# A change to a kernel

A Trainium2 kernel in Tile for eight cores. Each change is traced through the code before it is run; then its result is given, and at the end why.

## The inputs

From the reference program:

~~~python
D_MODEL = 1024
BATCH = 1
SEQ = 512
DEPTH = 1
N_MEM = 256
EPS = 1e-6
MLSTM_HEADS = 4
MLSTM_HEAD_DIM = D_MODEL // MLSTM_HEADS
MLSTM_DIM = MLSTM_HEADS * MLSTM_HEAD_DIM
MLSTM_CHUNK = 128
CONV_WIDTH = 4
SGU_GROUPS = 8
SGU_GROUP_DIM = D_MODEL // SGU_GROUPS
SGU_DIM = SGU_GROUPS * SGU_GROUP_DIM
SGU_CHUNK = 128
N_BRANCH = 2
IN_WIDTHS = (2 * MLSTM_DIM, MLSTM_DIM, MLSTM_DIM, MLSTM_HEADS, MLSTM_HEADS, SGU_DIM, SGU_DIM, N_BRANCH * D_MODEL)
IN_DIM = sum(IN_WIDTHS)
SPLIT_POINTS = tuple(int(s) for s in np.cumsum(IN_WIDTHS)[:-1])
XATTN_HEADS = 4
XATTN_HEAD_DIM = D_MODEL // XATTN_HEADS
XATTN_DIM = XATTN_HEADS * XATTN_HEAD_DIM
MOE_GROUPS = 4
EXPERTS_PER_GROUP = 8
N_EXPERTS = MOE_GROUPS * EXPERTS_PER_GROUP
MOE_TOPK = 2
EXPERT_FF = D_MODEL // 2
MOE_BLOCK = 128
kernel_name = 'hybrid_mlstm_sgu_xattn_hmoe'
~~~

The reference program's inputs, by name, type and shape, before any split over the cores:

~~~text
x: bfloat16 [1, 512, 1024]
mem: bfloat16 [1, 256, 1024]
norm_mix_g: bfloat16 [1, 1024]
w_in: bfloat16 [1, 1024, 8200]
b_gate: bfloat16 [1, 2048]
b_if: bfloat16 [1, 8]
conv_w: bfloat16 [1, 4, 2048]
conv_b: bfloat16 [1, 2048]
mh_norm_g: bfloat16 [1, 1024]
sgu_norm_g: bfloat16 [1, 1024]
w_s: bfloat16 [1, 8, 128, 128]
b_s: bfloat16 [1, 8, 128]
w_out: bfloat16 [1, 1024, 1024]
norm_x_g: bfloat16 [1, 1024]
norm_mem_g: bfloat16 [1, 1024]
w_xq: bfloat16 [1, 1024, 1024]
w_xkv: bfloat16 [1, 1024, 2048]
w_xo: bfloat16 [1, 1024, 1024]
norm_moe_g: bfloat16 [1, 1024]
w_rg: bfloat16 [1, 1024, 4]
b_rg: bfloat16 [1, 4]
w_re: bfloat16 [1, 1024, 32]
b_re: bfloat16 [1, 32]
w1: bfloat16 [1, 32, 1024, 512]
w3: bfloat16 [1, 32, 1024, 512]
w2: bfloat16 [1, 32, 512, 1024]
norm_f_g: bfloat16 [1024]
~~~

## The kernel

This version passes the check below. Parts that the changes do not touch are left out, as marked.

~~~python
import concourse.bass as bass
from concourse import mybir
f32 = mybir.dt.float32
f32r = mybir.dt.float32r
bf16 = mybir.dt.bfloat16
f16 = mybir.dt.float16
AF = mybir.ActivationFunctionType
ALU = mybir.AluOpType
AX = mybir.AxisListType
EPS = 1e-6
P8 = ("core_a", "core_b", "hbm")
GROUPS = [list(range(8))]
CAP = 64
def input_shard_spec():
    return {
        "w_s": (None, P8, None, None),
        "b_s": (None, P8, None),
        "mh_norm_g": (None, P8),
        "sgu_norm_g": (None, P8),
    }
def kernel(tc, ins, outs):
    nc = tc.nc
    V, S, T, G, D = nc.vector, nc.scalar, nc.tensor, nc.gpsimd, nc.sync
# ... lines 24 to 32 left out
    with es:
        cp = es.enter_context(tc.tile_pool(name="cp", bufs=1))
        wp = es.enter_context(tc.tile_pool(name="wp", bufs=13))
        sp = es.enter_context(tc.tile_pool(name="sp", bufs=1))
        tp = es.enter_context(tc.tile_pool(name="tp", bufs=8))
        pm = es.enter_context(tc.tile_pool(name="pm", bufs=4, space=bass.MemoryType.PSUM))
        pt = es.enter_context(tc.tile_pool(name="pt", bufs=2, space=bass.MemoryType.PSUM))
        psm = es.enter_context(tc.tile_pool(name="psm", bufs=2, space=bass.MemoryType.PSUM))
        def W8(shape, dt, name):
            return wp.tile(shape, dt, name=name, tag="W8")
        def W4(shape, dt, name):
            return wp.tile(shape, dt, name=name, tag="W4", bufs=5)
        def W2(shape, dt, name):
            return wp.tile(shape, dt, name=name, tag="W2", bufs=8)
        def t512(dt=f32, name="t512", shape=None):
            return tp.tile(shape or [128, 512], dt, name=name, tag="t512")
        def mm512(name="mm", shape=None):
            return pm.tile(shape or [128, 512], f32, name=name, tag="mm")
        def trp(shape, dt, name="tr"):
            return pt.tile(shape, dt, name=name, tag="tr")
        def smp(shape, name="smp"):
            return psm.tile(shape, f32, name=name, tag="sm")
        from concourse.masks import make_identity
        id32 = cp.tile([128, 128], f32, name="id32")
        make_identity(nc, id32[:])
        id16 = cp.tile([128, 128], bf16, name="id16")
        make_identity(nc, id16[:])
        id16h = cp.tile([128, 128], f16, name="id16h")
        V.tensor_copy(id16h[:], id32[:])
        ones32 = cp.tile([128, 128], f32, name="ones32")
        V.memset(ones32[:], 1.0)
        mhalf = cp.tile([128, 4], f32, name="mhalf")
        V.memset(mhalf[:], -0.5)
        tri32 = cp.tile([128, 128], f32, name="tri32")
        G.affine_select(tri32[:], ones32[:], pattern=[[1, 128]], compare_op=ALU.is_ge, fill=0.0, base=0, channel_multiplier=-1)
        pair32 = cp.tile([128, 128], f32, name="pair32")
# ... lines 69 to 71 left out
        tri64 = cp.tile([128, 128], bf16, name="tri64")
        V.tensor_copy(tri64[:], tri32[:])
        V.memset(tri64[0:64, 64:128], 0.0)
        one64 = cp.tile([128, 128], bf16, name="one64")
# ... lines 76 to 78 left out
        iot = cp.tile([128, 256], bf16, name="iot")
        G.iota(iot[:], pattern=[[1, 256]], base=1, channel_multiplier=0, allow_small_or_imprecise_dtypes=True)
        off = cp.tile([128, 4], f32, name="off")
        G.iota(off[:], pattern=[[CAP, 4]], base=0, channel_multiplier=0, allow_small_or_imprecise_dtypes=True)
        vE = cp.tile([128, 4, 129], f32, name="vE")
# ... lines 84 to 86 left out
        rows = cp.tile([48, 128], bf16, name="rows")
        cw = ins["conv_w"][0]
        wt = wp.tile([128, 8, 264], bf16, name="wt", tag="W4", bufs=5)
        wqk = W8([128, 8, 512], bf16, "wqk")
        memt = wp.tile([128, 2, 1024], bf16, name="memt", tag="W4", bufs=5)
        wkv = wp.tile([128, 2, 8, 128], bf16, name="wkv", tag="W4", bufs=5)
# ... lines 93 to 104 left out
        bif = cp.tile([128, 8], bf16, name="bif")
# ... lines 106 to 118 left out
        bsB = cp.tile([128, 128], bf16, name="bsB")
        D.dma_start(bsB[:], ins["b_s"][0, 0].partition_broadcast(128))
        ws = cp.tile([128, 128], bf16, name="ws")
        D.dma_start(ws[:], ins["w_s"][0, 0])
        xres = cp.tile([128, 512], bf16, name="xres")
        gx = cp.tile([128, 512], bf16, name="gx")
        gm = cp.tile([128, 512], bf16, name="gm")
        gf = cp.tile([128, 512], bf16, name="gf")
        for hf in range(2):
# ... lines 128 to 133 left out
        wr = cp.tile([128, 8, 36], bf16, name="wr")
        D.dma_start(wr[:, :, 0:4], ins["w_rg"][0].rearrange("(k p) c -> p k c", p=128))
        D.dma_start(wr[:, :, 4:36], ins["w_re"][0].rearrange("(k p) c -> p k c", p=128))
        br = cp.tile([128, 36], bf16, name="br")
        D.dma_start(br[:, 0:4], ins["b_rg"][0].partition_broadcast(128))
        D.dma_start(br[:, 4:36], ins["b_re"][0].partition_broadcast(128))
        def load_big(name):
            r = []
            src = ins[name][0].rearrange("(k p) c -> p k c", p=128)
            for q in range(2):
                t = W8([128, 4, 1024], bf16, f"{name}_{q}")
                D.dma_start(t[:], src[:, q * 4:q * 4 + 4, :])
                r.append(t)
            return lambda k: r[k // 4][:, k % 4, :]
        wrm = cp.tile([128, 512], bf16, name="wrm")
        V.memset(wrm[:], 0.0)
        def warm(n):
            ps = smp([128, 512], "warm")
            for _ in range(n):
                T.matmul(ps[:], lhsT=wrm[:, 0:128], rhs=wrm[:], start=True, stop=True)
        def rsqrt_mean(dst, ss, n, tmp):
            w = ss.shape[-1]
            V.tensor_scalar(tmp, ss, 1.0 / n, EPS, op0=ALU.mult, op1=ALU.add)
            G.tensor_tensor(dst, tmp, mhalf[:, 0:w], op=ALU.pow)
        def sumsq(acc, src, on_act, shape):
            junk = tp.tile(shape, bf16, name="junk", tag="junk", bufs=1)
            if on_act:
                S.activation(junk[:], src, AF.Square, accum_out=acc)
            else:
                V.scalar_tensor_tensor(junk[:], src, 1.0, src, op0=ALU.mult, op1=ALU.mult, accum_out=acc)
        def gain_T(src, n, cl, gcol, hi, lo, name):
            W = n * 128
            for k in range(8):
                ps = trp([128, 512], bf16, name + "T") if k % 2 else psm.tile([128, 512], bf16, name=name + "T", tag="sm")
                for j in range(n):
                    T.transpose(ps[:, j * 128:(j + 1) * 128], src[:, j, k * 128:(k + 1) * 128], id16[:])
                gc = cl[:, gcol + k:gcol + k + 1]
                S.activation(hi[:, k, :], ps[:, 0:W], AF.Copy, scale=gc)
                V.scalar_tensor_tensor(lo[:, k, :], ps[:, 0:W], gc, hi[:, k, :], op0=ALU.mult, op1=ALU.subtract)
        man = tc.manual_schedule(engines={mybir.EngineType.DVE, mybir.EngineType.Activation})
        with man:
            cols = cp.tile([128, 40], f32, name="cols")
# ... lines 176 to 181 left out
            cols2 = cp.tile([128, 40], f32, name="cols2")
            ssx = cp.tile([128, 4], f32, name="ssx")
            tmx = cp.tile([128, 4], f32, name="tmx")
            rsx = cp.tile([128, 4], f32, name="rsx")
# ... lines 186 to 188 left out
        def bcast_rows(dst, rs, n, name):
            ps = smp([128, n * 128], name + "p")
            for j in range(n):
                dg = tp.tile([128, 128], f32, name="diag", tag="diag", bufs=2)
                V.tensor_scalar(dg[:], id32[:], rs[:, j:j + 1], None, op0=ALU.mult)
                T.matmul(ps[:, j * 128:(j + 1) * 128], lhsT=ones32[:], rhs=dg[:], start=True, stop=True)
            S.copy(dst, ps[:])
        psA = [mm512(f"psA{j}") for j in range(4)]
        for c0, c1 in ((0, 128), (128, 264)):
# ... lines 198 to 202 left out
        rB = cp.tile([128, 512], f32, name="rB")
# ... lines 204 to 207 left out
        hb = cp.tile([128, 4], f32, name="hb")
# ... lines 209 to 211 left out
        gsv = cp.tile([128, 4, 128], f32, name="gsv")
        ssv = cp.tile([128, 4], f32, name="ssv")
        ifr = cp.tile([128, 4, 8], f32, name="ifr")
# ... lines 215 to 218 left out
        for j in range(4):
            sumsq(ssv[:, j:j + 1], gsv[:, j, :], False, [128, 128])
        def allgather(dst, src, pat="R p f -> S p R f"):
            with tc.collective(replica_groups=GROUPS, shared_outs=[dst], sems=1) as cc:
                (recv,) = cc.sems
                inc = cc.remote_dma_broadcast_einops(dst, src, remote_sem=recv, repeat=pat)
                cc.wait_inc(recv, inc, acquire=[dst])
        AG = dict(repeat="R p f -> S p R f")
        A2A = dict(rearrange="R p S f -> S p R f")
        def exchange(xs):
            with tc.collective(replica_groups=GROUPS, shared_outs=[x_[0] for x_ in xs], sems=len(xs)) as cc:
                sems = list(cc.sems)
                incs = [cc.remote_dma_broadcast_einops(d, s_, remote_sem=r, **kw) for (d, s_, kw), r in zip(xs, sems)]
                for (d, s_, kw), r, inc in zip(xs, sems, incs):
                    cc.wait_inc(r, inc, acquire=[d])
        def alltoall(dst, src, pat="R p S f -> S p R f"):
            with tc.collective(replica_groups=GROUPS, shared_outs=[dst], sems=1) as cc:
                (recv,) = cc.sems
                inc = cc.remote_dma_broadcast_einops(dst, src, remote_sem=recv, rearrange=pat)
                cc.wait_inc(recv, inc, acquire=[dst])
        ssvA = cp.tile([128, 8, 4], f32, name="ssvA")
        allgather(ssvA[:], ssv[:])
        ig = cp.tile([128, 4], f32, name="ig")
        fg = cp.tile([128, 4], f32, name="fg")
        V.tensor_copy(ig[:], ifr[:, :, bass.ds(hsel, 1)].rearrange("p j o -> p (j o)"))
        V.tensor_copy(fg[:], ifr[:, :, bass.ds(hsel + 4, 1)].rearrange("p j o -> p (j o)"))
        lf = cp.tile([128, 4], f32, name="lf")
        t0 = cp.tile([128, 4], f32, name="t0")
# ... lines 247 to 250 left out
        lfc = cp.tile([128, 4], f32, name="lfc")
# ... lines 252 to 255 left out
        def qk(c):
# ... lines 257 to 259 left out
            raw = tp.tile([128, 515], f32, name="raw", tag="raw", bufs=2)
# ... lines 261 to 270 left out
        gate_t = {}
        def proj(i):
            ps = mm512(f"psg{i}")
            for k in range(8):
# ... lines 275 to 291 left out
        Fc = cp.tile([128, 4], f32, name="Fc")
        V.tensor_copy(Fc[:], psF[:])
        ac = cp.tile([128, 4], f32, name="ac")
# ... lines 295 to 299 left out
        zrow = tp.tile([1, 512], f32, name="zrow", tag="raw", bufs=2)
        V.memset(zrow[:], 0.0)
        Mrow = tp.tile([1, 512], f32, name="Mrow", tag="raw", bufs=2)
        V.tensor_tensor_scan(Mrow[:], psr[0:1, :], zrow[:], 0.0, op0=ALU.max, op1=ALU.max)
        go = proj(1)
        ssm = cp.tile([128, 2], f32, name="ssm")
        rsm = cp.tile([128, 2], f32, name="rsm")
        tmm = cp.tile([128, 2], f32, name="tmm")
# ... lines 308 to 310 left out
        rBm = cp.tile([128, 256], f32, name="rBm")
# ... lines 312 to 315 left out
        MB = t512(f32, "MB")
# ... lines 317 to 320 left out
        enm = cp.tile([128, 4], f32, name="enm")
        V.tensor_tensor(enm[:], psm4[:], Fc[:], op=ALU.add)
        S.activation(enm[:], enm[:], AF.Exp, scale=-1.0)
        PT = []
        for j in range(4):
            W = 512 - 128 * j
            E = t512(f32, "E")
# ... lines 328 to 337 left out
        ssh = cp.tile([128, 4], f32, name="ssh")
        for i in range(4):
# ... lines 340 to 342 left out
            den = tp.tile([128, 1], f32, name="den", tag="den", bufs=4)
# ... lines 344 to 348 left out
        sshA = cp.tile([128, 8, 4], f32, name="sshA")
# ... lines 350 to 353 left out
        wsT = cp.tile([128, 128], f32, name="wsT")
        wsm = cp.tile([128, 128], bf16, name="wsm")
# ... lines 356 to 359 left out
        ssv2 = cp.tile([128, 4], f32, name="ssv2")
        V.tensor_reduce(ssv2[:], ssvA[:].rearrange("p r j -> p j r"), axis=AX.X, op=ALU.add)
        rsv = cp.tile([128, 4], f32, name="rsv")
        tmv = cp.tile([128, 4], f32, name="tmv")
        rsqrt_mean(rsv[:], ssv2[:], 1024, tmv[:])
        psmix = mm512("psmix")
        for j in range(4):
            vn = tp.tile([128, 128], f32, name="vn", tag="diag", bufs=2)
            V.tensor_scalar(vn[:], gsv[:, j, :], rsv[:, j:j + 1], None, op0=ALU.mult)
            T.matmul(psmix[:, j * 128:(j + 1) * 128], lhsT=vn[:], rhs=wsT[:], start=True, stop=True)
        bsh = cp.tile([128, 128], f32, name="bsh")
# ... lines 371 to 379 left out
        ssh2 = cp.tile([128, 4], f32, name="ssh2")
        V.tensor_tensor(ssh2[:].unsqueeze(1), sshA[:, bass.ds(hsel * 2, 1), :], sshA[:, bass.ds(hsel * 2 + 1, 1), :], op=ALU.add)
        rsh = cp.tile([128, 4], f32, name="rsh")
        tmh = cp.tile([128, 4], f32, name="tmh")
# ... lines 384 to 404 left out
        yrcv = cp.tile([128, 8, 2, 64], bf16, name="yrcv")
# ... lines 406 to 420 left out
        w1t, w3t, w2t = [], [], []
        def load_expert(e, after):
            for lst, nm, w, af in zip((w1t, w3t, w2t), ("w1", "w3", "w2"), (512, 512, 1024), after):
                t = W8([128, 4096 // w, w], bf16, f"{nm}_{e}")
                if af is not None:
                    G.tensor_copy(t[0:1, 0, 0:1], af)
                D.dma_start(t[:], ins[nm][0, bass.ds(pid + 8 * e, 1)].rearrange("o (k p) c -> p (o k) c", p=128))
                lst.append(t)
        load_expert(0, [None] * 3)
        load_expert(1, [yrcv[0:1, 0, 0, 0:1]] * 3)
        load_expert(2, [yrcv[0:1, 0, 0, 0:1]] * 3)
        def gemm_res(name, ident, res):
            ps = mm512(name)
            T.matmul(ps[:], lhsT=ident, rhs=res, start=True, stop=True)
            return ps
        def gemm_half(lhs, w, ps):
            for k in range(8):
                for l in range(2):
                    for hf in range(2):
                        T.matmul(ps[hf * 64:(hf + 1) * 64, :], lhsT=lhs[:, k, l, :], rhs=w(k)[:, hf * 512:(hf + 1) * 512],
                                 start=False, stop=True, skip_group_check=True)
            return ps
        def rms_pair(s1, name):
            pp = smp([128, 1], name + "p")
            T.matmul(pp[:], lhsT=pair32[:], rhs=s1[:], start=True, stop=True)
            r = cp.tile([128, 1], f32, name=name + "r")
            rsqrt_mean(r[:], pp[:], 1024, s1[:])
            return r
        def hilo_T(ps_in, gain, name, s1):
            o = W2([128, 2, 4, 2, 64], bf16, name)
            xs = []
            for q in range(2):
                xg = t512(f32, f"{name}g{q}", [128, 256])
                V.tensor_tensor(xg[:], ps_in[:, q * 256:(q + 1) * 256], gain[:, q * 256:(q + 1) * 256], op=ALU.mult)
                xs.append(xg)
            sumsq(s1[:], ps_in[:], True, [128, 512])
            for q in range(2):
                ps = trp([128, 512], f32, name + "T")
                for c in range(2):
                    T.transpose(ps[:, c * 128:(c + 1) * 128], xs[q][:, c * 128:(c + 1) * 128], id32[:])
                pv = ps[:, 0:256].rearrange("p (c h t) -> p h c t", c=2, h=2)
                S.copy(o[:, :, 2 * q:2 * q + 2, 0, :], pv)
                V.tensor_tensor(o[:, :, 2 * q:2 * q + 2, 1, :], pv, o[:, :, 2 * q:2 * q + 2, 0, :], op=ALU.subtract)
            return o[:].rearrange("p h c l t -> p (h c) l t"), xs
        pso = gemm_half(yrcv, wo, gemm_res("pso", id16[:], xres[:]))
        x1 = cp.tile([128, 512], f32, name="x1")
        with tc.manual_schedule(engines={mybir.EngineType.DVE, mybir.EngineType.Activation}):
            s1 = cp.tile([128, 1], f32, name="r1s")
            xqT, _ = hilo_T(pso, gx, "xqT", s1)
            r1 = rms_pair(s1, "r1")
            S.copy(x1[:], pso[:])
        nr1 = cp.tile([128, 2], f32, name="nr1")
        V.tensor_scalar(nr1[:, 0:1], r1[:], 1.0 / 16.0, None, op0=ALU.mult)
        V.tensor_scalar(nr1[:, 1:2], r1[:], -1.0 / 16.0, None, op0=ALU.mult)
        qx = [W2([128, 4, 64], f32, f"qx{g}") for g in range(2)]
        for g in range(2):
            psq = mm512(f"psq{g}", [128, 4, 128])
            for c in range(4):
                for k in range(8):
                    T.matmul(psq[:, c, :], lhsT=wxq(k)[:, (4 * g + c) * 128:(4 * g + c + 1) * 128], rhs=xqT[:, k].rearrange("p l t -> p (l t)"), start=(k == 0), stop=(k == 7))
            S.copy(qx[g][:], psq[:, :, 64:128])
            V.tensor_tensor(qx[g][:], psq[:, :, 0:64], qx[g][:], op=ALU.add)
        prT = []
        psx = gemm_res("psx", id32[:], x1[:])
        for hp in range(2):
            pss = mm512("pss")
            for dt_ in range(2):
                for hh in range(2):
                    R = 2 * (2 * hp + hh) + dt_
                    T.matmul(pss[hh * 64:(hh + 1) * 64, 0:256], lhsT=qx[hp][:, R % 4, :], rhs=kr[:, R, :], start=(dt_ == 0), stop=(dt_ == 1))
            mx = cp.tile([128, 2], f32, name=f"mx{hp}")
            V.tensor_reduce(mx[:, 0:1], pss[:, 0:256], axis=AX.X, op=ALU.max)
            V.tensor_tensor(mx[:, 1:2], mx[:, 0:1], nr1[:, 1:2], op=ALU.mult)
            pe = W2([128, 256], f32, f"pe{hp}")
            pr = cp.tile([128, 256], f16, name=f"pr{hp}")
            sm = cp.tile([128, 1], f32, name=f"sm{hp}")
            S.activation(pe[:], pss[:, 0:256], AF.Exp, scale=nr1[:, 0:1], bias=mx[:, 1:2], accum_out=sm[:])
            V.reciprocal(sm[:], sm[:])
            V.tensor_scalar(pr[:], pe[:], sm[:], None, op0=ALU.mult)
            psp = trp([128, 512], f16, "psp")
            for b in range(2):
                T.transpose(psp[:, b * 128:(b + 1) * 128], pr[:, b * 128:(b + 1) * 128], id16h[:])
            pT = cp.tile([128, 256], f16, name=f"prT{hp}")
            V.tensor_copy(pT[:], psp[:, 0:256])
            prT.append(pT)
        ao = W2([128, 8, 2, 64], bf16, "ao")
        for hp in range(2):
            psa = mm512("psa", [128, 4, 128])
            for r in range(4):
                R = 4 * hp + r
                hh = r // 2
                vv = vr[:, R, :].bitcast(f16).rearrange("p (l m c) -> p l m c", l=2, m=2)
                for mt in range(2):
                    for l in range(2):
                        T.matmul(psa[:, r, 0:64], lhsT=vv[:, l, mt, :], rhs=prT[hp][:, mt * 128 + hh * 64:mt * 128 + hh * 64 + 64],
                                 start=(mt == 0 and l == 0), stop=(mt == 1 and l == 1))
            hs = slice(4 * hp, 4 * hp + 4)
            S.copy(ao[:, hs, 0, :], psa[:, :, 0:64])
            V.tensor_tensor(ao[:, hs, 1, :], psa[:, :, 0:64], ao[:, hs, 0, :], op=ALU.subtract)
        psx = gemm_half(ao, wxo, psx)
        x2 = cp.tile([128, 512], f32, name="x2")
        with tc.manual_schedule(engines={mybir.EngineType.DVE, mybir.EngineType.Activation}):
            s2 = cp.tile([128, 1], f32, name="r2s")
            xmT, xms = hilo_T(psx, gm, "xmT", s2)
            r2 = rms_pair(s2, "r2")
            xsend = W2([128, 256], f32, "xsend")
            for q in range(2):
                S.activation(xsend[:, q * 128:(q + 1) * 128].bitcast(bf16), xms[q][:], AF.Copy, scale=r2[:])
            S.copy(x2[:], psx[:])
        xrcv = [W4([128, 8, 128], f32, f"xrcv{q}") for q in range(2)]
        psl = smp([128, 36], "psl")
        for k in range(8):
            for l in range(2):
                for hf in range(2):
                    T.matmul(psl[hf * 64:(hf + 1) * 64, :], lhsT=xmT[:, k, l, :], rhs=wr[:, k, :], start=(k == 0 and l == 0), stop=(k == 7 and l == 1))
        lg = cp.tile([128, 36], f32, name="lg")
        V.scalar_tensor_tensor(lg[:], psl[:], r2[:], br[:], op0=ALU.mult, op1=ALU.add)
        gmx = cp.tile([128, 1], f32, name="gmx")
        ngm = cp.tile([128, 1], f32, name="ngm")
        V.tensor_reduce(gmx[:], lg[:, 0:4], axis=AX.X, op=ALU.max)
        V.tensor_scalar(ngm[:], gmx[:], -1.0, None, op0=ALU.mult)
        gex = cp.tile([128, 4], f32, name="gex")
        gsm = cp.tile([128, 1], f32, name="gsm")
        S.activation(gex[:], lg[:, 0:4], AF.Exp, bias=ngm[:], accum_out=gsm[:])
        gad = cp.tile([128, 4], f32, name="gad")
        V.tensor_scalar(gad[:], lg[:, 0:4], gmx[:], -1e30, op0=ALU.is_lt, op1=ALU.mult)
        em = cp.tile([128, 32], f32, name="em")
        V.tensor_tensor(em[:].rearrange("p (g e) -> p g e", g=4), lg[:, 4:36].rearrange("p (g e) -> p g e", g=4), gad[:].unsqueeze(2).to_broadcast([128, 4, 8]), op=ALU.add)
        top = cp.tile([128, 8], f32, name="top")
        V.max(top[:], em[:])
        mk = cp.tile([128, 32], f32, name="mk")
        V.tensor_scalar(mk[:], em[:], top[:, 1:2], None, op0=ALU.is_ge)
        mrcv = cp.tile([128, 8, 32], f32, name="mrcv")
        dv = cp.tile([128, 1], f32, name="dv")
        V.tensor_tensor(dv[:], top[:, 1:2], top[:, 0:1], op=ALU.subtract)
        ev = cp.tile([128, 1], f32, name="ev")
        S.activation(ev[:], dv[:], AF.Exp)
        den = cp.tile([128, 1], f32, name="deng")
        V.scalar_tensor_tensor(den[:], ev[:], 1.0, gsm[:], op0=ALU.add, op1=ALU.mult)
        w1g = cp.tile([128, 2], f32, name="w1g")
        V.reciprocal(w1g[:, 0:1], den[:])
        V.tensor_tensor(w1g[:, 1:2], w1g[:, 0:1], ev[:], op=ALU.mult)
        gt = cp.tile([128, 32], f32, name="gt")
        gb_ = cp.tile([128, 32], f32, name="gb_")
        V.tensor_scalar(gb_[:], em[:], top[:, 1:2], w1g[:, 1:2], op0=ALU.is_equal, op1=ALU.mult)
        V.tensor_scalar(gt[:], em[:], top[:, 0:1], w1g[:, 0:1], op0=ALU.is_equal, op1=ALU.mult)
        V.tensor_tensor(gt[:], gt[:], gb_[:], op=ALU.add)
        grcv = cp.tile([128, 8, 32], f32, name="grcv")
        exchange([(xrcv[0][:], xsend[:, 0:128], AG), (mrcv[:], mk[:], AG), (xrcv[1][:], xsend[:, 128:256], AG), (grcv[:], gt[:], AG)])
        load_expert(3, [grcv[0:1, 0, 0:1]] * 3)
        xall = [t[:].bitcast(bf16) for t in xrcv]
        msk = cp.tile([128, 8, 4], bf16, name="msk")
        V.tensor_copy(msk[:].unsqueeze(3), mrcv[:].rearrange("p r (i c) -> p r i c", c=8)[:, :, :, bass.ds(pid, 1)])
        psP = smp([128, 8, 4], "psP")
        T.matmul(psP[:], lhsT=tri64[:], rhs=msk[:], start=True, stop=True)
        for R in range(7):
            T.matmul(psP[:, R + 1:8, :], lhsT=one64[:], rhs=msk[:, R:R + 1, :].to_broadcast([128, 7 - R, 4]), start=False, stop=True, skip_group_check=True)
        ok = cp.tile([128, 8, 4], f32, name="ok")
        posS = cp.tile([128, 8, 4], f32, name="posS")
        V.scalar_tensor_tensor(ok[:], psP[:], CAP + 0.5, msk[:], op0=ALU.is_lt, op1=ALU.mult)
        sl4 = cp.tile([128, 8, 4], f32, name="sl4")
        V.tensor_tensor(sl4[:], psP[:], off[:].unsqueeze(1).to_broadcast([128, 8, 4]), op=ALU.add)
        V.tensor_tensor(sl4[:], sl4[:], ok[:], op=ALU.mult)
        sl = cp.tile([128, 8], f32, name="sl")
        V.tensor_reduce(sl[:], sl4[:], axis=AX.X, op=ALU.add)
        oh = W4([128, 8, 256], bf16, "oh")
        og = W4([64, 8, 256], bf16, "og")
        for R in range(8):
            V.tensor_scalar(oh[:, R, :], iot[:], sl[:, R:R + 1], None, op0=ALU.is_equal)
        Gs = cp.tile([128, 8, 4], f32, name="Gs")
        V.tensor_copy(Gs[:].unsqueeze(3), grcv[:].rearrange("p r (i c) -> p r i c", c=8)[:, :, :, bass.ds(pid, 1)])
        gsel = cp.tile([128, 8], f32, name="gsel")
        V.tensor_reduce(gsel[:], Gs[:], axis=AX.X, op=ALU.add)
        for R in range(8):
            G.tensor_scalar(og[:, R, :], iot[0:64, :], sl[0:64, R:R + 1], gsel[0:64, R:R + 1], op0=ALU.is_equal, op1=ALU.mult)
        xgT = W4([128, 8, 256], bf16, "xgT")
        for c in range(4):
            pp = [mm512(f"psg{h}") for h in range(2)]
            for R in range(8):
                for h in range(2):
                    hs = slice(h * 64, h * 64 + 64)
                    T.matmul(pp[h][:, 0:256], lhsT=xall[c // 2][hs, R, (c % 2) * 128:(c % 2) * 128 + 128], rhs=oh[hs, R, :], start=(R == 0), stop=(R == 7))
            S.copy(xgT[:, c, :], pp[0][:, 0:256])
            V.tensor_copy(xgT[:, 4 + c, :], pp[1][:, 0:256])
        yall = W4([128, 2, 1024], bf16, "yall")
        S.copy(posS[:], psP[:])
        cm = cp.tile([128, 4], bf16, name="cm")
        with nc.allow_low_precision("counts of at most 8 are exact in bf16"):
            V.tensor_reduce(cm[:], msk[:].rearrange("p r e -> p e r"), axis=AX.X, op=ALU.add)
        psC = smp([128, 4], "psC")
        T.matmul(psC[:], lhsT=one64[:], rhs=cm[:], start=True, stop=True)
        cmx = cp.tile([128, 1], f32, name="cmx")
        V.tensor_reduce(cmx[:], psC[:], axis=AX.X, op=ALU.max)
        cmi = cp.tile([128, 1], mybir.dt.int32, name="cmi")
        V.tensor_copy(cmi[:], cmx[:])
        nmax = nc.values_load(cmi[0:1, 0:1], min_val=0, max_val=512)
        ovf = W8([128, 8, 512], bf16, "ovf")
        G.memset(ovf[:], 0.0)
        base = cp.tile([128, 1], f32, name="base")
        V.memset(base[:], float(CAP))
        off32 = cp.tile([128, 4], f32, name="off32")
        G.iota(off32[:], pattern=[[32, 4]], base=0, channel_multiplier=0, allow_small_or_imprecise_dtypes=True)
        GT, hh = [], []
        for g in range(2):
            p1, p3 = mm512("p1"), mm512("p3")
            for p, w in ((p1, w1t), (p3, w3t)):
                for k in range(8):
                    for e in range(2):
                        T.matmul(p[e * 64:(e + 1) * 64, :], lhsT=xgT[:, k, (2 * g + e) * 64:(2 * g + e + 1) * 64], rhs=w[2 * g + e][:, k, :], start=(k == 0), stop=(k == 7))
            s1 = t512(f32, "s1")
            S.activation(s1[:], p1[:], AF.Silu)
            hh_ = t512(bf16, "hh_")
            V.tensor_tensor(hh_[:], s1[:], p3[:], op=ALU.mult)
            hh.append(hh_)
        for g in range(2):
            pg = trp([128, 512], bf16, "pg")
            for R in range(8):
                T.transpose(pg[:, R * 64:(R + 1) * 64], og[:, R, g * 128:(g + 1) * 128], id16[0:64, 0:64])
            gte = W2([128, 512], bf16, f"GT{g}")
            V.tensor_copy(gte[:], pg[:])
            GT.append(gte)
        for g in range(2):
            ph = trp([128, 512], bf16, "ph")
            for f in range(4):
                T.transpose(ph[:, f * 128:(f + 1) * 128], hh[g][:, f * 128:(f + 1) * 128], id16[:])
            hT = t512(bf16, "hT")
            V.tensor_copy(hT[:], ph[:])
            for hf in range(2):
                py = mm512("py")
                for f in range(4):
                    for e in range(2):
                        T.matmul(py[e * 64:(e + 1) * 64, :], lhsT=hT[:, f * 128 + e * 64:f * 128 + e * 64 + 64], rhs=w2t[2 * g + e][:, f, hf * 512:(hf + 1) * 512], start=(f == 0), stop=(f == 3))
                (S.copy if hf else V.tensor_copy)(yall[:, g, hf * 512:(hf + 1) * 512], py[:])
        with tc.For_i(CAP, nmax, 32):
            tq = cp.tile([128, 8, 4], f32, name="tq")
            V.tensor_scalar(tq[:], posS[:], base[:], None, op0=ALU.subtract)
            okq = cp.tile([128, 8, 4], f32, name="okq")
            V.scalar_tensor_tensor(okq[:], tq[:], 0.5, msk[:], op0=ALU.is_gt, op1=ALU.mult)
            V.scalar_tensor_tensor(okq[:], tq[:], 32.5, okq[:], op0=ALU.is_lt, op1=ALU.mult)
            V.tensor_tensor(tq[:], tq[:], off32[:].unsqueeze(1).to_broadcast([128, 8, 4]), op=ALU.add)
            V.tensor_tensor(tq[:], tq[:], okq[:], op=ALU.mult)
            sq = cp.tile([128, 8], f32, name="sq")
            V.tensor_reduce(sq[:], tq[:], axis=AX.X, op=ALU.add)
            V.tensor_scalar(base[:], base[:], 32.0, None, op0=ALU.add)
            oq = W2([128, 8, 128], bf16, "oq")
            gq = W2([64, 8, 128], bf16, "gq")
            for R in range(8):
                V.tensor_scalar(oq[:, R, :], iot[:, 0:128], sq[:, R:R + 1], None, op0=ALU.is_equal)
                G.tensor_scalar(gq[:, R, :], iot[0:64, 0:128], sq[0:64, R:R + 1], gsel[0:64, R:R + 1], op0=ALU.is_equal, op1=ALU.mult)
            xq = W2([128, 8, 128], bf16, "xq")
            for c in range(4):
                pp = [mm512(f"psq{h}") for h in range(2)]
                for R in range(8):
                    for h in range(2):
                        hs = slice(h * 64, h * 64 + 64)
                        T.matmul(pp[h][:, 0:128], lhsT=xall[c // 2][hs, R, (c % 2) * 128:(c % 2) * 128 + 128], rhs=oq[hs, R, :], start=(R == 0), stop=(R == 7))
                S.copy(xq[:, c, :], pp[0][:, 0:128])
                V.tensor_copy(xq[:, 4 + c, :], pp[1][:, 0:128])
            pgq = trp([128, 512], bf16, "pgq")
            for R in range(8):
                T.transpose(pgq[:, R * 64:(R + 1) * 64], gq[:, R, :], id16[0:64, 0:64])
            GTq = W2([128, 512], bf16, "GTq")
            V.tensor_copy(GTq[:], pgq[:])
            p1, p3 = mm512("p1q"), mm512("p3q")
            for p, w in ((p1, w1t), (p3, w3t)):
                for k in range(8):
                    for e in range(4):
                        T.matmul(p[e * 32:(e + 1) * 32, :], lhsT=xq[:, k, e * 32:(e + 1) * 32], rhs=w[e][:, k, :], start=(k == 0), stop=(k == 7), tile_position=(0, e * 32))
            s1 = t512(f32, "s1q")
            S.activation(s1[:], p1[:], AF.Silu)
            hq = t512(bf16, "hq")
            V.tensor_tensor(hq[:], s1[:], p3[:], op=ALU.mult)
            ph = trp([128, 512], bf16, "phq")
            for f in range(4):
                T.transpose(ph[:, f * 128:(f + 1) * 128], hq[:, f * 128:(f + 1) * 128], id16[:])
            hT = t512(bf16, "hTq")
            V.tensor_copy(hT[:], ph[:])
            yq = W2([128, 1024], bf16, "yq")
            for hf in range(2):
                py = mm512("pyq")
                for f in range(4):
                    for e in range(4):
                        T.matmul(py[e * 32:(e + 1) * 32, :], lhsT=hT[:, f * 128 + e * 32:f * 128 + e * 32 + 32], rhs=w2t[e][:, f, hf * 512:(hf + 1) * 512], start=(f == 0), stop=(f == 3), tile_position=(0, e * 32))
                (S.copy if hf else V.tensor_copy)(yq[:, hf * 512:(hf + 1) * 512], py[:])
            for R in range(8):
                ps = mm512("pcq")
                for hf in range(2):
                    T.matmul(ps[hf * 64:(hf + 1) * 64, :], lhsT=GTq[:, R * 64:(R + 1) * 64], rhs=yq[:, hf * 512:(hf + 1) * 512], start=True, stop=True)
                V.tensor_tensor(ovf[:, R, :], ps[:], ovf[:, R, :], op=ALU.add)
        rpt = []
        for q in range(2):
            part = W4([128, 8, 256], bf16, f"part{q}")
            rp = W4([128, 8, 256], bf16, f"rpt{q}")
            for R2 in range(4):
                ps = mm512("pc")
                for i in range(2):
                    R = 2 * R2 + i
                    for g in range(2):
                        for hf in range(2):
                            T.matmul(ps[hf * 64:(hf + 1) * 64, i * 256:(i + 1) * 256], lhsT=GT[g][:, R * 64:(R + 1) * 64],
                                     rhs=yall[:, g, hf * 512 + q * 256:hf * 512 + q * 256 + 256], start=(g == 0), stop=(g == 1))
                V.tensor_tensor(part[:, 2 * R2:2 * R2 + 2, :], ps[:].rearrange("p (r c) -> p r c", r=2), ovf[:, 2 * R2:2 * R2 + 2, q * 256:(q + 1) * 256], op=ALU.add)
            alltoall(rp[:], part[:])
            rpt.append(rp)
        ss3 = cp.tile([128, 2], f32, name="ss3")
        psf = []
        for q in range(2):
            ps = mm512(f"psf{q}")
            T.matmul(ps[:, 0:256], lhsT=id32[:], rhs=x2[:, q * 256:(q + 1) * 256], start=True, stop=True)
            for R in range(8):
                T.matmul(ps[:, 0:256], lhsT=id16[:], rhs=rpt[q][:, R, :], start=False, stop=True, skip_group_check=True)
            sumsq(ss3[:, q:q + 1], ps[:, 0:256], True, [128, 256])
            psf.append(ps)
        pp3 = smp([128, 1], "pp3")
        for q in range(2):
            T.matmul(pp3[:], lhsT=pair32[:], rhs=ss3[:, q:q + 1], start=(q == 0), stop=(q == 1))
        r3 = cp.tile([128, 1], f32, name="r3")
        tm3 = cp.tile([128, 1], f32, name="tm3")
        rsqrt_mean(r3[:], pp3[:], 1024, tm3[:])
        ov = out[0].rearrange("(r t) d -> t r d", t=64)
        for q in range(2):
            fin = W2([128, 256], bf16, f"fin{q}")
            V.scalar_tensor_tensor(fin[:], psf[q][:, 0:256], r3[:], gf[:, q * 256:(q + 1) * 256], op0=ALU.mult, op1=ALU.mult)
            fall = W4([128, 8, 256], bf16, f"fall{q}")
            allgather(fall[:], fin[:])
            for hf in range(2):
                c0 = hf * 512 + q * 256
                (D if hf else S).dma_start(ov[:, :, c0:c0 + 256], fall[hf * 64:(hf + 1) * 64, :, :])
~~~

## The check

Each version is built for the chip and then run in the instruction-level simulator with its race detector on. The run must end, and the outputs must be finite and agree with the reference within bounds. A version can fail by a data race, a semaphore race, a deadlock, NaN or inf, wrong values, a read of memory that it has not written, or a refusal by the build. The simulator fills memory that was never written with NaN and refuses most reads of bytes that still belong to an earlier tile. Tile gives a tile its slot at its first write; tiles of one tag take their slots in the order in which the code first writes them, while other ready work may be reordered; a deadlock over slots is found when the kernel is built. The race detector takes semaphore waits and drains, with what follows from them, as order. Queue order serves between TensorE's matmuls and transposes, except in the row-tile case below; on another engine it does not order a compute instruction's write after an earlier compute instruction's read, whatever the distance. It also counts as data races, when nothing orders them, two engines on one PSUM bank and 32-partition quadrant, reads included; two matmuls from different row tiles of one tiling mode into one bank and quadrant; and two Pool instructions in which different Q7 cores both read or both write the same 16 partitions, the cores being counted from each operand's start partition. A wait on an engine's compute instruction covers its earlier compute instructions. Most reads of SBUF or PSUM bytes last written under another tensor's name are refused, padding included.

## Change 1, to the kernel above

~~~diff
--- before.py
+++ after.py
@@ -567,7 +567,7 @@
         V.tensor_tensor(gt[:], gt[:], gb_[:], op=ALU.add)
         grcv = cp.tile([128, 8, 32], f32, name="grcv")
         exchange([(xrcv[0][:], xsend[:, 0:128], AG), (mrcv[:], mk[:], AG), (xrcv[1][:], xsend[:, 128:256], AG), (grcv[:], gt[:], AG)])
-        load_expert(3, [grcv[0:1, 0, 0:1]] * 3)
+        load_expert(3, [None, None, grcv[0:1, 0, 0:1]])
         xall = [t[:].bitcast(bf16) for t in xrcv]
         msk = cp.tile([128, 8, 4], bf16, name="msk")
         V.tensor_copy(msk[:].unsqueeze(3), mrcv[:].rearrange("p r (i c) -> p r i c", c=8)[:, :, :, bass.ds(pid, 1)])
@@ -576,7 +576,6 @@
         for R in range(7):
             T.matmul(psP[:, R + 1:8, :], lhsT=one64[:], rhs=msk[:, R:R + 1, :].to_broadcast([128, 7 - R, 4]), start=False, stop=True, skip_group_check=True)
         ok = cp.tile([128, 8, 4], f32, name="ok")
-        posS = cp.tile([128, 8, 4], f32, name="posS")
         V.scalar_tensor_tensor(ok[:], psP[:], CAP + 0.5, msk[:], op0=ALU.is_lt, op1=ALU.mult)
         sl4 = cp.tile([128, 8, 4], f32, name="sl4")
         V.tensor_tensor(sl4[:], psP[:], off[:].unsqueeze(1).to_broadcast([128, 8, 4]), op=ALU.add)
@@ -592,18 +591,8 @@
         gsel = cp.tile([128, 8], f32, name="gsel")
         V.tensor_reduce(gsel[:], Gs[:], axis=AX.X, op=ALU.add)
         for R in range(8):
-            G.tensor_scalar(og[:, R, :], iot[0:64, :], sl[0:64, R:R + 1], gsel[0:64, R:R + 1], op0=ALU.is_equal, op1=ALU.mult)
-        xgT = W4([128, 8, 256], bf16, "xgT")
-        for c in range(4):
-            pp = [mm512(f"psg{h}") for h in range(2)]
-            for R in range(8):
-                for h in range(2):
-                    hs = slice(h * 64, h * 64 + 64)
-                    T.matmul(pp[h][:, 0:256], lhsT=xall[c // 2][hs, R, (c % 2) * 128:(c % 2) * 128 + 128], rhs=oh[hs, R, :], start=(R == 0), stop=(R == 7))
-            S.copy(xgT[:, c, :], pp[0][:, 0:256])
-            V.tensor_copy(xgT[:, 4 + c, :], pp[1][:, 0:256])
-        yall = W4([128, 2, 1024], bf16, "yall")
-        S.copy(posS[:], psP[:])
+            V.tensor_scalar(og[:, R, :], iot[0:64, :], sl[0:64, R:R + 1], gsel[0:64, R:R + 1], op0=ALU.is_equal, op1=ALU.mult)
+        posS = cp.tile([128, 8, 4], f32, name="posS")
         cm = cp.tile([128, 4], bf16, name="cm")
         with nc.allow_low_precision("counts of at most 8 are exact in bf16"):
             V.tensor_reduce(cm[:], msk[:].rearrange("p r e -> p e r"), axis=AX.X, op=ALU.add)
@@ -613,115 +602,121 @@
         V.tensor_reduce(cmx[:], psC[:], axis=AX.X, op=ALU.max)
         cmi = cp.tile([128, 1], mybir.dt.int32, name="cmi")
         V.tensor_copy(cmi[:], cmx[:])
+        S.copy(posS[:], psP[:])
         nmax = nc.values_load(cmi[0:1, 0:1], min_val=0, max_val=512)
-        ovf = W8([128, 8, 512], bf16, "ovf")
-        G.memset(ovf[:], 0.0)
-        base = cp.tile([128, 1], f32, name="base")
-        V.memset(base[:], float(CAP))
-        off32 = cp.tile([128, 4], f32, name="off32")
-        G.iota(off32[:], pattern=[[32, 4]], base=0, channel_multiplier=0, allow_small_or_imprecise_dtypes=True)
-        GT, hh = [], []
-        for g in range(2):
+        def gather(dst, ohs, w):
+            for c in range(4):
+                pp = [mm512(f"psg{h}") for h in range(2)]
+                for R in range(8):
+                    for h in range(2):
+                        hs = slice(h * 64, h * 64 + 64)
+                        T.matmul(pp[h][:, 0:w], lhsT=xall[c // 2][hs, R, (c % 2) * 128:(c % 2) * 128 + 128], rhs=ohs[hs, R, :], start=(R == 0), stop=(R == 7))
+                S.copy(dst[:, c, :], pp[0][:, 0:w])
+                V.tensor_copy(dst[:, 4 + c, :], pp[1][:, 0:w])
+        def up(xT, es_):
+            n = 128 // len(es_)
             p1, p3 = mm512("p1"), mm512("p3")
             for p, w in ((p1, w1t), (p3, w3t)):
                 for k in range(8):
-                    for e in range(2):
-                        T.matmul(p[e * 64:(e + 1) * 64, :], lhsT=xgT[:, k, (2 * g + e) * 64:(2 * g + e + 1) * 64], rhs=w[2 * g + e][:, k, :], start=(k == 0), stop=(k == 7))
+                    for i, (e, c0) in enumerate(es_):
+                        T.matmul(p[i * n:(i + 1) * n, :], lhsT=xT[:, k, c0:c0 + n], rhs=w[e][:, k, :], start=(k == 0), stop=(k == 7), tile_position=(0, i * n))
             s1 = t512(f32, "s1")
             S.activation(s1[:], p1[:], AF.Silu)
             hh_ = t512(bf16, "hh_")
             V.tensor_tensor(hh_[:], s1[:], p3[:], op=ALU.mult)
-            hh.append(hh_)
-        for g in range(2):
+            return hh_
+        def gateT(src, c0):
             pg = trp([128, 512], bf16, "pg")
             for R in range(8):
-                T.transpose(pg[:, R * 64:(R + 1) * 64], og[:, R, g * 128:(g + 1) * 128], id16[0:64, 0:64])
-            gte = W2([128, 512], bf16, f"GT{g}")
+                T.transpose(pg[:, R * 64:(R + 1) * 64], src[:, R, c0:c0 + 128], id16[0:64, 0:64])
+            gte = W2([128, 512], bf16, "GT")
             V.tensor_copy(gte[:], pg[:])
-            GT.append(gte)
-        for g in range(2):
+            return gte
+        def down(hh_, es_, dst):
+            n = 128 // len(es_)
             ph = trp([128, 512], bf16, "ph")
             for f in range(4):
-                T.transpose(ph[:, f * 128:(f + 1) * 128], hh[g][:, f * 128:(f + 1) * 128], id16[:])
+                T.transpose(ph[:, f * 128:(f + 1) * 128], hh_[:, f * 128:(f + 1) * 128], id16[:])
             hT = t512(bf16, "hT")
             V.tensor_copy(hT[:], ph[:])
             for hf in range(2):
                 py = mm512("py")
                 for f in range(4):
-                    for e in range(2):
-                        T.matmul(py[e * 64:(e + 1) * 64, :], lhsT=hT[:, f * 128 + e * 64:f * 128 + e * 64 + 64], rhs=w2t[2 * g + e][:, f, hf * 512:(hf + 1) * 512], start=(f == 0), stop=(f == 3))
-                (S.copy if hf else V.tensor_copy)(yall[:, g, hf * 512:(hf + 1) * 512], py[:])
-        with tc.For_i(CAP, nmax, 32):
+                    for i, (e, _) in enumerate(es_):
+                        T.matmul(py[i * n:(i + 1) * n, :], lhsT=hT[:, f * 128 + i * n:f * 128 + i * n + n], rhs=w2t[e][:, f, hf * 512:(hf + 1) * 512], start=(f == 0), stop=(f == 3), tile_position=(0, i * n))
+                (S.copy if hf else V.tensor_copy)(dst[:, hf * 512:(hf + 1) * 512], py[:])
+        off32 = cp.tile([128, 4], f32, name="off32")
+        G.iota(off32[:], pattern=[[32, 4]], base=0, channel_multiplier=0, allow_small_or_imprecise_dtypes=True)
+        base = cp.tile([128, 1], f32, name="base")
+        V.memset(base[:], float(CAP))
+        def next_slots():
             tq = cp.tile([128, 8, 4], f32, name="tq")
+            okq = cp.tile([128, 8, 4], f32, name="okq")
+            sq = cp.tile([128, 8], f32, name="sq")
             V.tensor_scalar(tq[:], posS[:], base[:], None, op0=ALU.subtract)
-            okq = cp.tile([128, 8, 4], f32, name="okq")
             V.scalar_tensor_tensor(okq[:], tq[:], 0.5, msk[:], op0=ALU.is_gt, op1=ALU.mult)
             V.scalar_tensor_tensor(okq[:], tq[:], 32.5, okq[:], op0=ALU.is_lt, op1=ALU.mult)
             V.tensor_tensor(tq[:], tq[:], off32[:].unsqueeze(1).to_broadcast([128, 8, 4]), op=ALU.add)
             V.tensor_tensor(tq[:], tq[:], okq[:], op=ALU.mult)
-            sq = cp.tile([128, 8], f32, name="sq")
             V.tensor_reduce(sq[:], tq[:], axis=AX.X, op=ALU.add)
             V.tensor_scalar(base[:], base[:], 32.0, None, op0=ALU.add)
             oq = W2([128, 8, 128], bf16, "oq")
             gq = W2([64, 8, 128], bf16, "gq")
             for R in range(8):
                 V.tensor_scalar(oq[:, R, :], iot[:, 0:128], sq[:, R:R + 1], None, op0=ALU.is_equal)
-                G.tensor_scalar(gq[:, R, :], iot[0:64, 0:128], sq[0:64, R:R + 1], gsel[0:64, R:R + 1], op0=ALU.is_equal, op1=ALU.mult)
+                V.tensor_scalar(gq[:, R, :], iot[0:64, 0:128], sq[0:64, R:R + 1], gsel[0:64, R:R + 1], op0=ALU.is_equal, op1=ALU.mult)
             xq = W2([128, 8, 128], bf16, "xq")
-            for c in range(4):
-                pp = [mm512(f"psq{h}") for h in range(2)]
-                for R in range(8):
-                    for h in range(2):
-                        hs = slice(h * 64, h * 64 + 64)
-                        T.matmul(pp[h][:, 0:128], lhsT=xall[c // 2][hs, R, (c % 2) * 128:(c % 2) * 128 + 128], rhs=oq[hs, R, :], start=(R == 0), stop=(R == 7))
-                S.copy(xq[:, c, :], pp[0][:, 0:128])
-                V.tensor_copy(xq[:, 4 + c, :], pp[1][:, 0:128])
-            pgq = trp([128, 512], bf16, "pgq")
-            for R in range(8):
-                T.transpose(pgq[:, R * 64:(R + 1) * 64], gq[:, R, :], id16[0:64, 0:64])
-            GTq = W2([128, 512], bf16, "GTq")
-            V.tensor_copy(GTq[:], pgq[:])
-            p1, p3 = mm512("p1q"), mm512("p3q")
-            for p, w in ((p1, w1t), (p3, w3t)):
-                for k in range(8):
-                    for e in range(4):
-                        T.matmul(p[e * 32:(e + 1) * 32, :], lhsT=xq[:, k, e * 32:(e + 1) * 32], rhs=w[e][:, k, :], start=(k == 0), stop=(k == 7), tile_position=(0, e * 32))
-            s1 = t512(f32, "s1q")
-            S.activation(s1[:], p1[:], AF.Silu)
-            hq = t512(bf16, "hq")
-            V.tensor_tensor(hq[:], s1[:], p3[:], op=ALU.mult)
-            ph = trp([128, 512], bf16, "phq")
-            for f in range(4):
-                T.transpose(ph[:, f * 128:(f + 1) * 128], hq[:, f * 128:(f + 1) * 128], id16[:])
-            hT = t512(bf16, "hTq")
-            V.tensor_copy(hT[:], ph[:])
-            yq = W2([128, 1024], bf16, "yq")
-            for hf in range(2):
-                py = mm512("pyq")
-                for f in range(4):
-                    for e in range(4):
-                        T.matmul(py[e * 32:(e + 1) * 32, :], lhsT=hT[:, f * 128 + e * 32:f * 128 + e * 32 + 32], rhs=w2t[e][:, f, hf * 512:(hf + 1) * 512], start=(f == 0), stop=(f == 3), tile_position=(0, e * 32))
-                (S.copy if hf else V.tensor_copy)(yq[:, hf * 512:(hf + 1) * 512], py[:])
-            for R in range(8):
-                ps = mm512("pcq")
-                for hf in range(2):
-                    T.matmul(ps[hf * 64:(hf + 1) * 64, :], lhsT=GTq[:, R * 64:(R + 1) * 64], rhs=yq[:, hf * 512:(hf + 1) * 512], start=True, stop=True)
-                V.tensor_tensor(ovf[:, R, :], ps[:], ovf[:, R, :], op=ALU.add)
-        rpt = []
-        for q in range(2):
-            part = W4([128, 8, 256], bf16, f"part{q}")
-            rp = W4([128, 8, 256], bf16, f"rpt{q}")
-            for R2 in range(4):
-                ps = mm512("pc")
-                for i in range(2):
-                    R = 2 * R2 + i
-                    for g in range(2):
+            gather(xq, oq, 128)
+            return xq, gq
+        PAIR = [[(0, 0), (1, 64)], [(2, 128), (3, 192)]]
+        QUAD = [(e, e * 32) for e in range(4)]
+        partT = W8([128, 2, 8, 256], bf16, "part")
+        part = [partT[:, q] for q in range(2)]
+        def experts(extra):
+            groups = list(PAIR)
+            hh = [up(xgT, g) for g in groups]
+            GT = [gateT(og, g * 128) for g in range(2)]
+            if extra:
+                xq, gq = next_slots()
+                hh.append(up(xq, QUAD))
+                GT.append(gateT(gq, 0))
+                groups.append(QUAD)
+            ys = []
+            for h_, g in zip(hh, groups):
+                y_ = W2([128, 1024], bf16, "ye")
+                down(h_, g, y_)
+                ys.append(y_)
+            for q in range(2):
+                for R2 in range(4):
+                    ps = mm512("pc")
+                    for i in range(2):
+                        R = 2 * R2 + i
+                        for g in range(len(ys)):
+                            for hf in range(2):
+                                T.matmul(ps[hf * 64:(hf + 1) * 64, i * 256:(i + 1) * 256], lhsT=GT[g][:, R * 64:(R + 1) * 64],
+                                         rhs=ys[g][:, hf * 512 + q * 256:hf * 512 + q * 256 + 256], start=(g == 0), stop=(g == len(ys) - 1))
+                    (S.copy if R2 % 2 else V.tensor_copy)(part[q][:, 2 * R2:2 * R2 + 2, :], ps[:].rearrange("p (r c) -> p r c", r=2))
+        xgT = W4([128, 8, 256], bf16, "xgT")
+        gather(xgT, oh, 256)
+        with tc.If(nmax > CAP, preferred_fallthrough_block=False) as over:
+            experts(True)
+            with tc.If(nmax > CAP + 32):
+                with tc.For_i(CAP + 32, nmax, 32):
+                    xq, gq = next_slots()
+                    h_ = up(xq, QUAD)
+                    G_ = gateT(gq, 0)
+                    y_ = W2([128, 1024], bf16, "ye")
+                    down(h_, QUAD, y_)
+                    for R in range(8):
+                        ps = mm512("pcq")
                         for hf in range(2):
-                            T.matmul(ps[hf * 64:(hf + 1) * 64, i * 256:(i + 1) * 256], lhsT=GT[g][:, R * 64:(R + 1) * 64],
-                                     rhs=yall[:, g, hf * 512 + q * 256:hf * 512 + q * 256 + 256], start=(g == 0), stop=(g == 1))
-                V.tensor_tensor(part[:, 2 * R2:2 * R2 + 2, :], ps[:].rearrange("p (r c) -> p r c", r=2), ovf[:, 2 * R2:2 * R2 + 2, q * 256:(q + 1) * 256], op=ALU.add)
-            alltoall(rp[:], part[:])
-            rpt.append(rp)
+                            T.matmul(ps[hf * 64:(hf + 1) * 64, :], lhsT=G_[:, R * 64:(R + 1) * 64], rhs=y_[:, hf * 512:(hf + 1) * 512], start=True, stop=True)
+                        for q in range(2):
+                            V.tensor_tensor(part[q][:, R, :], ps[:, q * 256:(q + 1) * 256], part[q][:, R, :], op=ALU.add)
+        with over.Else():
+            experts(False)
+        rpt = [W4([128, 8, 256], bf16, f"rpt{q}") for q in range(2)]
+        exchange([(rpt[q][:], part[q], A2A) for q in range(2)])
         ss3 = cp.tile([128, 2], f32, name="ss3")
         psf = []
         for q in range(2):
@@ -738,11 +733,12 @@
         tm3 = cp.tile([128, 1], f32, name="tm3")
         rsqrt_mean(r3[:], pp3[:], 1024, tm3[:])
         ov = out[0].rearrange("(r t) d -> t r d", t=64)
+        fin = [W2([128, 256], bf16, f"fin{q}") for q in range(2)]
+        fall = [W4([128, 8, 256], bf16, f"fall{q}") for q in range(2)]
         for q in range(2):
-            fin = W2([128, 256], bf16, f"fin{q}")
-            V.scalar_tensor_tensor(fin[:], psf[q][:, 0:256], r3[:], gf[:, q * 256:(q + 1) * 256], op0=ALU.mult, op1=ALU.mult)
-            fall = W4([128, 8, 256], bf16, f"fall{q}")
-            allgather(fall[:], fin[:])
+            V.scalar_tensor_tensor(fin[q][:], psf[q][:, 0:256], r3[:], gf[:, q * 256:(q + 1) * 256], op0=ALU.mult, op1=ALU.mult)
+        exchange([(fall[q][:], fin[q][:], AG) for q in range(2)])
+        for q in range(2):
             for hf in range(2):
                 c0 = hf * 512 + q * 256
-                (D if hf else S).dma_start(ov[:, :, c0:c0 + 256], fall[hf * 64:(hf + 1) * 64, :, :])
+                (D if hf else S).dma_start(ov[:, :, c0:c0 + 256], fall[q][hf * 64:(hf + 1) * 64, :, :])
~~~

### Trace

1. Hunks in order.
 - `load_expert(3, [None, None, grcv...])`: `w1_3` and `w3_3` (tag W8, 13 slots) lose their Pool copy; only `w2_3` keeps it.
 - `posS` is declared later, and `og` moves from Pool to VectorE. `yall` (W4) goes. `S.copy(posS[:], psP[:])` moves after `cmi`.
 - `ovf` (W8) goes. `gather`, `up`, `gateT`, `down` and `next_slots` become functions (tags mm, t512, tr, W2).
 - `partT` is one W8 tile [128,2,8,256]; `part0` and `part1` leave W4.
 - `experts` runs under `tc.If(nmax > CAP)` or its `Else`, with an inner `If` and `For_i(CAP + 32, nmax, 32)`.
 - Two alltoalls become one `exchange` with A2A; two final allgathers become one `exchange` with AG.

2. Early weight loads: can `w1_3` overwrite a live slot, or wait for ever? `D.dma_start(t[:], ...)` is now the first write, as in `load_expert(0, [None] * 3)`. Experts 0 to 2 hold nine slots. The visible earlier weights `wo`, `wxq` and `wxo` have last readers in `pso`, `psq` and `psx`, all before the exchange in the code. The slot release therefore needs nothing after `w1_3`. If the SP queue stalls on that wait, it stalls on matmuls that do not need `w1_3`. The W8 loads before the experts are partly left out, but experts 0 to 3 plus one more tile is 13, the same count as with `ovf`. The remaining Pool copy writes `t[0:1, 0, 0:1]` from `grcv`, and the DMA then overwrites that element, which Tile orders. No cycle.

3. `V.tensor_scalar(og[:, R, :], iot[0:64, :], sl[0:64, ...], gsel[0:64, ...])`: the pointer scalars `sl` and `gsel` are both f32, so they have the same dtype, as the Trainium skill's VectorE page requires of two scalars in one instruction. All operands are SBUF starting at partition 0, so no quadrant differs. `gsel` is reduced from `Gs` just above. `gq` has the same form. Writing 64 partitions suffices, because `gateT` transposes a [64,128] slice with `id16[0:64, 0:64]`. Legal.

4. `psP` and `posS`: does `psP` still hold its bank at the later copy? Tag sm has 2 slots: `psP` and `psC`. The next sm tile is `pp3`, near the end. `psP` is read by V (`ok`, `sl4`) and then by S, and Tile serialises two engines on one bank. `posS` is written before `next_slots` reads it. Closed.

5. W4 slots (5): `xrcv0`, `xrcv1`, `oh`, `og`, `xgT` fill the five. `rpt0` and `rpt1` take slots whose tiles have their last reads in the branches or in the gather; `fall0` and `fall1` follow. Each `rpt` waits on readers earlier in the code, never on itself. Before the change `yall`, `part0` and `part1` were also in this tag, so pressure falls. Peers write `rpt` remotely; it is named in `shared_outs`, the same protocol as the removed `alltoall`.

6. W2 slots (8) in `experts(True)`: first writes are GT0, GT1, oq, gq, xq, GT2, ye0, ye1, ye2, which is nine. Does the ninth deadlock? `oq` ends with `gather(xq, oq, 128)`, `gq` with `gateT(gq, 0)` and `xq` with `up(xq, QUAD)`. All three precede `down`. So `ye2` finds a slot, with at most GT0-2 and ye0-2 live at the combine: six. Before the branch, `xsend` ends with the exchange, and `xqT`, `qx`, `pe`, `ao` and `xmT` end earlier. The inner loop needs oq, gq, xq, GT and ye, five, after those six end. `Else` needs four. `fin` needs two. No cycle.

7. t512 (8) with three groups: s1 and hh_ three times, then three hT. Each s1 ends at its product and each hh_ at its transposes; `hh0` to `hh2` plus one s1 or hT is about four live. mm (4): `p1`, `p3` are two, `pp` two, `py` and `pc` one each. tr (2): `pg`, `ph` are copied out at once. All rotate.

8. `cp` tiles `tq`, `okq`, `sq` are made twice, by `experts(True)` and by the loop body, with bufs=1. The first set's last reads are `sq` in the `oq` and `gq` comparisons, before the loop. The second takes the slot afterwards. `base` is deliberately outside and carries state.

9. Loop numbers. `base` starts at 64. The call in `experts(True)` covers `tq` 1 to 32, ranks 65 to 96, then adds 32. The loop starts at 96 with `base` 96: first trip ranks 97 to 128, second 129 to 160; the trip at counter 480, the last possible, covers 481 to 512. With `nmax` = 64 the outer test is false and `Else` suffices, because `ok` admits ranks up to 64. With `nmax` = 96 the inner test is false and rank 96 is already served. No rank is lost or doubled.

10. Expert indices. PAIR gives n = 64, columns 0, 64, 128, 192, equal to `(2*g+e)*64`; QUAD gives n = 32, columns 0, 32, 64, 96, matching `off32`. `tile_position=(0, i * n)` is (0,0) or (0,64), agreeing with the output's start partition and with the operands at partition 0. `down` writes rows `i*n`, and `GT[2]` has its rows as 32 slots per expert, so the contraction matches `ye2`.

11. Combine bank: `start=(g == 0)` clears bits on both quadrant pairs for i = 0, g = 0, 1, 2 accumulate, and then i = 1 starts. Its clear hits columns 0 to 255, but that group is complete, and the skill's PSUM page says the clear leaves data. `hf` uses partitions 0-63 and 64-127, different quadrants. All are K = 128, one row tile. Sound for two or three groups.

12. Gather row tiles: h = 0 and h = 1 read partitions 0-63 and 64-127 but write separate `pp` tiles, and two live tiles never share a bank. No conflict.

13. `partT`: who writes it before the exchange? R2 = 0..3 and q = 0, 1 write all 16 rows of [8,256] in either branch, under the one tile declared before the `If`. Its bytes are 2·8·256·2 = 8192, the W8 size. Could `Else` lack a slot, since the first write stands in the `If`? The tile is read after both branches, so its release lies after them; the slot stays assigned. In the overflow loop, `part[q][:, R, :]` is added to `ps[:, q*256:(q+1)*256]`: one PSUM input, and column `hf*512 + q*256` on row half `hf`, the same mapping as the combine. Initialised before it is read.

14. Control flow: `over.Else()` directly follows its `If`, the inner `If` being nested inside the first. `nmax` comes from `cmi` before both. Peers may take different branches, but no collective stands inside either, so every core reaches the same exchanges. The `preferred_fallthrough_block` argument is not documented in the printed lines; no finding rests on it.

15. The exchanges: `kw` becomes `rearrange="R p S f -> S p R f"`, what `alltoall` passed, with a semaphore per transfer and a wait per destination. `part[q]` is an AP with 128 partitions and contiguous rows. `fin` and `fall` keep shapes [128,256] and [128,8,256]; both `fin` are written before the exchange, and the output DMAs read `fall[q]` after `acquire`. `psf`, two mm tiles, stays live until `fin`. Separate semaphores leave no shared count.

16. Weighing: no fault was met. The riskiest new access is `partT`, first written inside a conditional and read by the exchange; it is closed by `experts(True)` and `experts(False)` both writing every row under that name. Next is the ninth W2 tile, closed by `gather(xq, oq, 128)` ending `oq`. What remains is how the builder merges branch state. The forecast is a pass.

Verdict before the run: it passes the check (chance of passing: 80 in 100).

### Result

The version passed the check.

## Why change 1 passed

A near version deadlocked:

~~~text
concourse.bass_interp.DeadlockException: Deadlock detected!
Tile part1_1417 (needed by I-1957, InstTensorCopy from kernel.py::697) is waiting for a slot of tag 'W4' of pool 'wp' (bufs=5); all of that tag's slots are held by og_1367, part0_1416, xgT_1418, xrcv0_1261, xrcv1_1262.
If the tiles on a line above must be live at the same time, raise bufs= for their tag or give some of them another tag.
Core 0, ins I-2000, BassTileConditionalBlock from kernel.py::702 deadlocked waiting for instruction I-1985, InstTensorCopy from kernel.py::697 to complete in instruction I-2000
[cut]
~~~

From that version to this one:

~~~diff
--- before.py
+++ after.py
@@ -568,5 +568,5 @@
         grcv = cp.tile([128, 8, 32], f32, name="grcv")
         exchange([(xrcv[0][:], xsend[:, 0:128], AG), (mrcv[:], mk[:], AG), (xrcv[1][:], xsend[:, 128:256], AG), (grcv[:], gt[:], AG)])
-        load_expert(3, [grcv[0:1, 0, 0:1]] * 3)
+        load_expert(3, [None, None, grcv[0:1, 0, 0:1]])
         xall = [t[:].bitcast(bf16) for t in xrcv]
         msk = cp.tile([128, 8, 4], bf16, name="msk")
@@ -671,5 +671,6 @@
         PAIR = [[(0, 0), (1, 64)], [(2, 128), (3, 192)]]
         QUAD = [(e, e * 32) for e in range(4)]
-        part = [W4([128, 8, 256], bf16, f"part{q}") for q in range(2)]
+        partT = W8([128, 2, 8, 256], bf16, "part")
+        part = [partT[:, q] for q in range(2)]
         def experts(extra):
             groups = list(PAIR)
@@ -698,5 +699,5 @@
         xgT = W4([128, 8, 256], bf16, "xgT")
         gather(xgT, oh, 256)
-        with tc.If(nmax > CAP) as over:
+        with tc.If(nmax > CAP, preferred_fallthrough_block=False) as over:
             experts(True)
             with tc.If(nmax > CAP + 32):
@@ -716,5 +717,5 @@
             experts(False)
         rpt = [W4([128, 8, 256], bf16, f"rpt{q}") for q in range(2)]
-        exchange([(rpt[q][:], part[q][:], A2A) for q in range(2)])
+        exchange([(rpt[q][:], part[q], A2A) for q in range(2)])
         ss3 = cp.tile([128, 2], f32, name="ss3")
         psf = []
~~~

The easiest place to break was W4, with five slots, across the conditional. `xall` (`xrcv0`, `xrcv1`), `og` and `xgT` are created outside `tc.If` and read inside its arms. The near version also first wrote `part0` and `part1` there, in tag W4: six tiles for five slots. Its message names exactly this: `part1_1417` waits while `og_1367`, `part0_1416`, `xgT_1418`, `xrcv0_1261` and `xrcv1_1262` hold all five, and `BassTileConditionalBlock` cannot complete.

In program order `up(xgT, g)` and `gateT(og, g * 128)` precede the combine, so a plain last-read count frees two slots. The holders in the message show those slots were not freed. The likely reason is that an `If` is scheduled as one unit, so outer tiles stay held until it ends. `oh`, last read in `gather(xgT, oh, 256)` before the `If`, is not a holder.

`partT = W8([128, 2, 8, 256], bf16, "part")` prevents this. W4 then holds four tiles in the block. W8 holds twelve expert weights plus `partT`, exactly 13 of `bufs=13`, in 2·8·256·2 = 8192 bytes each, the size of a `w1` tile. `rpt0` and `rpt1` are first written after the join.

On a chip. No chip run of this version is shown, and a pass in the simulator leaves that open.

The trace in hindsight. The forecast was right, but steps 5 and 13 decided it without the count that matters. Step 5, "so pressure falls", is false in the overflow code: the removed `For_i` held three visible W4 tiles (`xrcv0`, `xrcv1`, `yall`), while the new `If` holds four (`xrcv0`, `xrcv1`, `og`, `xgT`). The gather peak stays at five. Step 2 did reach 13 in W8, but did not say that all 13 are held through the block; it also rested on left-out loads. Step 13's "the slot stays assigned" was a guess about the builder; the pass settles it for this kernel, and likewise the doubt over `preferred_fallthrough_block` in step 14. Step 10's "(0,0) or (0,64)" is true of `PAIR` only: `QUAD` has n = 32 and also uses (0,32) and (0,96), which agree with its output partitions as well. Other counts hold.

To carry over. When code moves into a `tc.If`, count per tag the outer tiles read in either arm together with the tiles first written there and read after the join, as all held at once.
